# A change to a kernel

A Trainium2 kernel in Tile. Each change is traced through the code before it is run; then its result is given, and at the end why.

## The inputs

From the reference program:

~~~python
D_MODEL = 1024
BATCH = 1
SEQ = 256
DEPTH = 1
CHUNK = 64
Q_BLOCK = 128
MLA_HEADS = 8
Q_LORA = 384
KV_LORA = 256
NOPE_DIM = 64
ROPE_DIM = 32
V_DIM = 64
ROPE_THETA = 10000.0
POOL_WIDTH = 512
POOL_WINDOWS = (2, 4, 8, 16)
N_POOL_GROUPS = len(POOL_WINDOWS)
POOL_GROUP_DIM = POOL_WIDTH // N_POOL_GROUPS
MEM_LEN = 256
MEM_HEADS = 4
MEM_HEAD_DIM = D_MODEL // MEM_HEADS
N_GROUPS = 4
EXPERTS_PER_GROUP = 8
N_EXPERTS = N_GROUPS * EXPERTS_PER_GROUP
EXPERT_FF = 256
TOP_K = 2
EPS = 1e-6
IN_SPLITS = tuple(int(v) for v in np.cumsum([Q_LORA, KV_LORA, ROPE_DIM, POOL_WIDTH, D_MODEL]))
IN_COLS = Q_LORA + KV_LORA + ROPE_DIM + POOL_WIDTH + 2 * D_MODEL
DEPTH_2 = 2
GRID_W = 64
HEAD_DIM = 64
A_Q_HEADS = 8
A_KV_HEADS = 2
A_GROUP = A_Q_HEADS // A_KV_HEADS
B_HEADS = 4
B_V_DIM = 2 * HEAD_DIM
A_WIDTH = A_Q_HEADS * HEAD_DIM
B_WIDTH = B_HEADS * B_V_DIM
A_Q_COLS = A_Q_HEADS * HEAD_DIM
A_KV_COLS = A_KV_HEADS * HEAD_DIM
B_QK_COLS = 2 * B_HEADS * HEAD_DIM
N_BRANCH = 2
def setup_inputs(seed=0):
    out = dict(first_inputs(seed))
    for name, value in second_inputs(seed + 1).items():
        if name != "x":
            out[name + "_2"] = value
    return out
def setup_inputs(seed=0):
    import zlib
    import numpy as np
    out = dict(_drawn_inputs(seed))
    spreads = {}
    factors = {'mix_norm_g': 4.214,
     'q_norm_g': 8.0,
     'kv_norm_g': 7.362,
     'xattn_norm_g': 8.0,
     'mem_norm_g': 7.152,
     'b_router_group': 8.0,
     'b_router_expert': 4.045,
     'final_norm_g': 3.037,
     'ada_b_2': 4.83,
     'norm_g_2': 7.346,
     'qk_g_2': 8.0,
     'lam_p_2': 3.19,
     'subln_g_2': 38.707,
     'b_gate_2': 51.074,
     'final_g_2': 8.304}
    for name, (base, spread) in spreads.items():
        noise = np.random.default_rng([zlib.crc32(name.encode()), seed]).standard_normal(out[name].shape)
        drawn = base * np.exp(spread * noise) if base else spread * noise
        out[name] = __import__('jax').numpy.asarray(drawn.astype(out[name].dtype))
    for name, factor in factors.items():
        out[name] = (out[name] * factor).astype(out[name].dtype)
    return out
~~~

## The kernel

This version passes the check below. Parts that the changes do not touch are left out, as marked.

~~~python
import math
from contextlib import ExitStack
import numpy as np
import concourse.bass as bass
import concourse.tile as tile
from concourse import mybir
from concourse.bass import ds
F32 = mybir.dt.float32
F32R = mybir.dt.float32r
I32 = mybir.dt.int32
AF = mybir.ActivationFunctionType
ALU = mybir.AluOpType
AX = mybir.AxisListType
PSUM = bass.MemoryType.PSUM
P = 128
D = 1024
S = 256
NT = 2
KD = D // P
EPS = 1e-6
NEG = -1.0e30
FF = 2816
FB = 256
NFB = FF // FB
DEPTH2 = 2
CAP = 32
MIX_S4 = 9
MOE_URG = 300
MOE_R0 = 2
MOE_WX = 3
MOE_SP = 2
MOE_T = 0
MOE_WP = 2
# ... lines 34 to 40 stand in the diff
N_RAW = 4
N_HI = 8
LAG = 2
def _constants():
    c = {}
    p = np.arange(P)
    c["ident"] = np.eye(P, dtype=np.float32)
    c["ones"] = np.ones((P, P), np.float32)
    tri = (p[:, None] < p[None, :]).astype(np.float32)
    iota = np.broadcast_to(np.arange(CAP, dtype=np.float32), (P, CAP))
    down = np.broadcast_to(np.arange(8, 0, -1, dtype=np.float32), (P, 8))
    blk = np.zeros((P, NGRP, 32), np.float32)
    for j in range(NGRP):
        blk[p, j, EPG * j + p // CAP] = 1.0
    c["moe"] = np.concatenate([tri, iota, blk.reshape(P, -1), down], axis=1)
    mq = np.zeros((2, S), np.float32)
    mk = np.zeros((2, S), np.float32)
    mq[0, 0:64] = 1.0
# ... lines 59 to 64 left out
    for g, w in enumerate((2, 4, 8, 16)):
# ... lines 66 to 89 left out
def _kp(w):
    k, n = w.shape
    return w.reshape(k // P, P, n).transpose(1, 0, 2).reshape(P, -1)
# ... lines 93 to 123 left out
COL_OFF, NCOL = _offsets([(n, _COLW[n]) for n, _ in _COLS])
ROW_OFF, NROW = _offsets([(n, w) for n, w, _ in _ROWS])
ROW_W = {n: w for n, w, _ in _ROWS}
class Piece:
    __slots__ = ("key", "kind", "n", "src", "off", "raw", "hi", "lo", "tag", "t_load", "t_hi", "place")
    def __init__(self, key, kind, n, src):
        self.key, self.kind, self.n, self.src = key, kind, n, src
        self.off = self.raw = self.hi = self.lo = self.tag = None
        self.t_load = self.t_hi = -LAG
    def half(self, i):
        if self.tag is None and len(self.place[0]) == 2:
            return self.place[0][i]
        raw = self.place[0][0] if self.tag is None else self.raw
        return raw[:, i * 512:(i + 1) * 512]
class Stream:
    def __init__(self, K, order):
        self.K = K
        self.rec = order is None
        self.order = [] if order is None else order
        self.pos = self.i_dma = self.i_hi = self.i_lo = self.clock = 0
        self.live = {"raw": 0, "hi": 0, "lo": 0}
        self.cap = {"raw": N_RAW, "hi": N_HI, "lo": N_HI}
        self.hold = math.inf
        self.extra = []
        self.deferred = []
        self.ada_done = {}
    def _load(self, p, tag):
        K = self.K
        p.tag, p.t_load = tag, self.clock
        if tag is None:
            p.place = self.extra.pop(0)
            n = PIECE // len(p.place[0])
            for i, x in enumerate(p.place[0]):
                K.nc.sync.dma_start(x, K.piece_ap(p)[:, i * n:(i + 1) * n])
        else:
            self.live[tag] += 1
            p.raw = K.wpool.tile([P, PIECE], F32, name="w", tag=tag, bufs=self.cap[tag])
            K.nc.sync.dma_start(p.raw[:, : p.n], K.piece_ap(p))
    @staticmethod
    def _halves(p):
        return [slice(c, min(c + 512, p.n)) for c in range(0, p.n, 512)]
    def _hi(self, p):
        K = self.K
        self.live["hi"] += 1
        p.t_hi = self.clock
        p.hi = K.wpool.tile([P, PIECE], F32R, name="whi", tag="hi", bufs=N_HI)
        for sl in self._halves(p):
            K.nc.scalar.activation(p.hi[:, sl], p.raw[:, sl], AF.Copy)
    def _lo(self, p):
        K = self.K
        self.live["lo"] += 1
        p.lo = K.wpool.tile([P, PIECE], F32R, name="wlo", tag="lo", bufs=N_HI)
        for sl in self._halves(p):
            K.nc.vector.tensor_sub(p.lo[:, sl], p.raw[:, sl], p.hi[:, sl].bitcast(F32))
        self.live[p.tag] -= 1
        p.raw = None
    def pump(self, upto=-1, raw=N_RAW):
        if self.rec:
            return
        order, live, cap = self.order, self.live, dict(self.cap, raw=raw)
        moved = True
        while moved:
            moved = False
            while self.i_lo < self.i_hi:
                p = order[self.i_lo]
                must = self.i_lo <= upto
                if self.i_lo >= self.hold and p.kind != "R" and not must:
                    break
                if p.kind == "S":
                    if live["lo"] >= cap["lo"] or not must and self.clock - p.t_hi < LAG:
                        break
                    self._lo(p)
                elif p.kind == "A":
                    if not must and self.clock - p.t_load < LAG:
                        break
                    self._ada(p)
                self.i_lo += 1
                moved = True
            while self.i_hi < self.i_dma:
                p = order[self.i_hi]
                if p.kind == "S":
                    if self.i_hi >= self.hold and self.i_hi > upto:
                        break
                    if live["hi"] >= cap["hi"] or live["lo"] >= cap["lo"] or self.i_hi > upto and self.clock - p.t_load < LAG:
                        break
                    self._hi(p)
                self.i_hi += 1
                moved = True
            while self.i_dma < len(order):
                p = order[self.i_dma]
                tags = ["raw", "hi", "lo"] if p.kind == "R" and self.i_lo >= self.i_dma else ["raw"]
                tag = next((x for x in tags if live[x] < cap[x]), None)
                if tag is None and not (p.kind == "R" and self.extra):
                    break
                self._load(p, tag)
                self.i_dma += 1
                moved = True
    def hold_after(self, n):
        if not self.rec:
            at = [i for i, p in enumerate(self.order) if i >= self.pos and p.kind == "S"]
            self.hold = at[n] if n < len(at) else math.inf
    def _run_deferred(self, force=None):
        keep = []
        for due, name, fn in self.deferred:
            if due <= self.clock or name == force:
                fn()
            else:
                keep.append((due, name, fn))
        self.deferred = keep
    def get(self, key, kind, n, src):
        self.clock += 1
        if self.rec:
            p = Piece(key, kind, n, src)
            self.order.append(p)
            self._load(p, "raw")
            if kind == "S":
                self._hi(p)
                self._lo(p)
            return p
        while self.order[self.pos].kind == "A":
            self.pump(self.pos)
            self.pos += 1
        p = self.order[self.pos]
        assert p.key == key, (p.key, key)
        self.pump(self.pos)
        self._run_deferred()
        assert p.kind == "R" or p.lo is not None
        self.pos += 1
        return p
    def done(self, *ps):
        for p in ps:
            if p.kind == "S":
                self.live["hi"] -= 1
                self.live["lo"] -= 1
            elif p.tag is not None:
                self.live[p.tag] -= 1
            elif p.place[1]:
                self.extra.append(p.place)
            p.raw = p.hi = p.lo = None
        self.pump()
    def _ada(self, p):
        _, l, m, i = p.key
        self.K.ada_piece(l, m, i, p.raw)
        self.live[p.tag] -= 1
        p.raw = None
        if i == KD - 1:
            self.deferred.append((self.clock + 2, (l, m), lambda: self.K.ada_finish(l, m)))
    def ada_need(self, l, m):
        if (l, m) not in self.ada_done:
            if self.rec:
                self.order.append(Piece(("need", l, m), "N", 0, None))
                for i in range(KD):
                    p = Piece(("ada", l, m, i), "A", PIECE, None)
                    self._load(p, "raw")
                    self._ada(p)
            else:
                at = next((i for i, p in enumerate(self.order) if p.key == ("ada", l, m, KD - 1)))
                if self.i_lo <= at:
                    self.pump(at)
            self._run_deferred((l, m))
        return self.ada_done[(l, m)]
def _ada_src(l, m, i):
    return lambda inp: inp["ada_w_2"][l][i * P:(i + 1) * P, m * D:(m + 1) * D]
def plan(order):
    seq = [p for p in order if p.kind != "N"]
    need = {}
    n = 0
    for p in order:
        if p.kind == "N":
# ... lines 293 to 295 left out
    first = next(i for i, p in enumerate(seq) if p.key[0] == "ffn")
    moe = next(i for i, p in enumerate(seq) if p.kind == "R")
    vecs = sorted(need)
    at = []
    early = vecs[:ADA_EARLY]
    k = 0
    tot = KD * len(early)
    for l, m in early:
        for i in range(KD):
            at.append((8 + (moe - 16 - 8) * (k + 1) / tot, (l, m, i)))
# ... lines 306 to 308 left out
    tot = KD * len(late)
    k = 0
    for l, m in late:
        for i in range(KD):
            at.append((first + 12 + (end - first - 12) * (k + 1) / tot, (l, m, i)))
            k += 1
    cap = len(seq)
    for i in reversed(range(len(at))):
        l, m, q = at[i][1]
        cap = min(cap, need[(l, m)] - 8 - (KD - 1 - q), at[i][0])
        at[i] = (cap, at[i][1])
    out = []
    j = 0
    for i, p in enumerate(seq):
        while j < len(at) and at[j][0] <= i:
            l, m, q = at[j][1]
            out.append(Piece(("ada", l, m, q), "A", PIECE, _ada_src(l, m, q)))
            j += 1
        out.append(Piece(p.key, p.kind, p.n, p.src))
# ... lines 328 to 330 left out
class Kernel:
    def __init__(self, ctx, tc, aps, order, stop=None):
# ... lines 333 to 336 left out
        self.wpool = e(tc.tile_pool(name="wpool", bufs=1))
        self.psum = e(tc.tile_pool(name="psum", bufs=1, space=PSUM))
        self._tags = {}
        self.S = Stream(self, order)
# ... lines 341 to 344 left out
    def piece_ap(self, p):
        if self.S.rec:
            return self.a["w"][0: P * p.n].rearrange("(p n) -> p n", p=P)
        if p.kind == "R":
            return self.a["wm"][p.off][:, : p.n]
        return self.a["w"][p.off: p.off + P * p.n].rearrange("(p n) -> p n", p=P)
    def ct(self, shape, dt=F32, name="c", tag=None, bufs=1):
        return self.cpool.tile(shape, dt, name=name, tag=tag or name, bufs=bufs)
    def ps(self, tag, name="ps"):
        bufs = {"acc": 4, "mm": 2, "tr": 2}[tag]
        return self.psum.tile([P, 512], F32, name=name, tag=tag, bufs=bufs)
    def load(self, dst, src):
        self.tc.keep_in_program_order(self.nc.scalar.dma_start(dst, src))
    def row(self, dst, name, off=0, n=None, pin=True):
        n = ROW_W[name] if n is None else n
# ... lines 360 to 365 left out
    def mm3(self, out, xh, xl, wh, wl, start, stop):
        mm = self.nc.tensor.matmul
        mm(out, lhsT=xh, rhs=wh, start=start, stop=False)
        mm(out, lhsT=xh, rhs=wl, start=False, stop=False)
        mm(out, lhsT=xl, rhs=wh, start=False, stop=stop)
# ... lines 371 to 393 left out
    def ss(self, dst, src, scale=1.0):
        junk = self.ct([P, 512], mybir.dt.bfloat16, name="junk")
# ... lines 396 to 406 left out
    def split_T(self, hi, lo, src, gain=None):
        A, V = self.nc.scalar, self.nc.vector
        if gain is None:
            A.activation(hi, src, AF.Copy)
            V.tensor_sub(lo, src, hi.bitcast(F32))
        else:
            A.activation(hi, src, AF.Identity, scale=gain)
            V.scalar_tensor_tensor(lo, src, gain, hi.bitcast(F32), op0=ALU.mult, op1=ALU.subtract)
    def transpose_split(self, hi, lo, src, kts, t, k0=0):
        for b in range(0, kts, 4):
            n = min(4, kts - b)
            o = self.ps("tr")
# ... lines 419 to 421 left out
            sl = (slice(None), slice(k0 + b, k0 + b + n), slice(t * P, (t + 1) * P))
            self.split_T(hi[sl], lo[sl], ov)
    def defer(self, n, fn):
        self._later.append([n, fn])
    def tick(self):
        due = []
        for x in self._later:
            x[0] -= 1
            if x[0] <= 0:
                due.append(x)
# ... lines 432 to 438 left out
    def dense(self, name, hi, lo, kt, width, src, evac, cb=512, tag="acc", outer=None, mid=None, pre=None, post=None):
# ... lines 440 to 442 left out
        else:
            groups = [([b], b == 0 and mid is not None or b == nb - 1 and post is not None) for b in range(nb)]
        for gi, (blocks, out) in enumerate(groups):
            last = gi == len(groups) - 1
            parts = []
            for b in blocks:
                n = min(cb, width - b * cb)
                per = min(kt, PIECE // n)
                parts += [(b, n, g, min(per, kt - g)) for g in range(0, kt, per)]
            got, outs = {}, {}
            steps = [(t, q) for t in range(NT) for q in parts] if out else [(t, q) for q in parts for t in range(NT)]
            for si, (t, (b, n, g, gn)) in enumerate(steps):
                if (b, g) not in got:
                    sl = (g * P, (g + gn) * P, b * cb, b * cb + n)
                    got[b, g] = self.S.get((name, b, g), "S", gn * n,
                                           lambda inp, sl=sl: _kp(src(inp)[sl[0]:sl[1], sl[2]:sl[3]]))
# ... lines 459 to 462 left out
                for k in range(gn):
                    sk = (slice(None), g + k, slice(t * P, (t + 1) * P))
                    self.mm3(o, hi[sk], lo[sk], p.hi[:, k * n:(k + 1) * n], p.lo[:, k * n:(k + 1) * n],
                             g + k == 0, g + k == kt - 1)
                if last and post is not None and si == len(steps) - 1:
                    post(0)
                if g + gn == kt:
                    evac(t, b, o)
                    if pre is not None:
                        pre(t, b)
                if t == 1:
                    self.S.done(p)
                if gi == 0 and mid is not None and t == 0 and (b, n, g, gn) == parts[-1]:
# ... lines 476 to 480 left out
    def run(self, gen):
        for _ in gen:
# ... lines 483 to 494 left out
    def ada_piece(self, l, m, i, raw):
        V = self.nc.vector
        if i == 0:
            self.ada_acc = self.ct([P, D], name="adaacc", bufs=2)
        acc = self.ada_acc
        c = self.c_act[:, i:i + 1]
        for sl in (slice(0, 512), slice(512, D)):
            if i == 0:
                V.tensor_scalar(acc[:, sl], raw[:, sl], c, None, op0=ALU.mult)
            else:
                V.scalar_tensor_tensor(acc[:, sl], raw[:, sl], c, acc[:, sl], op0=ALU.mult, op1=ALU.add)
        self.ada_accs[(l, m)] = acc
    def ada_finish(self, l, m):
        nc = self.nc
        acc = self.ada_accs.pop((l, m))
        if m % 3 == 2:
            r = self.ct([P, D], name="growt", tag="grow", bufs=3)
            self.row(r, "ada_b", (l * 9 + m) * D, D)
            for h in range(2):
                o = self.ps("tr")
                nc.tensor.matmul(o, lhsT=self.ones, rhs=acc[:, h * 512:(h + 1) * 512], start=True, stop=True)
                nc.vector.tensor_add(r[:, h * 512:(h + 1) * 512], r[:, h * 512:(h + 1) * 512], o)
        else:
            r = self.ct([P, KD], name="acolt", tag="acol", bufs=6)
            o = self.ps("tr")
            for k in range(KD):
                nc.tensor.matmul(o[:, k: k + 1], lhsT=acc[:, k * P:(k + 1) * P], rhs=self.ones[:, 0:1],
                                 start=True, stop=True)
            nc.vector.tensor_add(r, o[:, :KD], self.gcol("ada_b", (l * 9 + m) * 8, 8))
# ... lines 524 to 526 left out
        self.S.ada_done[(l, m)] = r
    def xs_tile(self, dt=F32, name="xs"):
        return self.cpool.tile([P, D], dt, name=name, tag="xs", bufs=2)
    def gain_row(self, name, pin=True):
        r = self.ct([P, D], name="growt", tag="grow", bufs=3)
        self.row(r, name, pin=pin)
        return r
    def build(self):
# ... lines 535 to 537 left out
        self.h = [self.ct([P, D], name=f"h{t}") for t in range(NT)]
        self.cst = self.ct([P, 256], name="cst")
        self.ident, self.ones = self.cst[:, 0:128], self.cst[:, 128:256]
        self.cols = self.ct([P, NCOL], name="cols")
        self.xh = self.ct([P, KD, S], F32R, name="xh")
        self.xl = self.ct([P, KD, S], F32R, name="xl")
        self.ada_accs = {}
        self.c_act = self.ct([P, 8], name="c_act")
# ... lines 546 to 549 left out
        self.S.pump(raw=2)
# ... lines 551 to 553 left out
        self.S.pump()
# ... lines 555 to 559 left out
        for f in (self.mixer, self.cross_moe, self.block2):
            norm = f(norm)
            if self.stop == f.__name__ or norm is None:
                break
        self.flush()
        if norm is not None and not isinstance(norm, NormOut):
# ... lines 566 to 569 left out
    def mixer(self, nrm):
# ... lines 571 to 573 left out
        with self.phase("mix1") as pool:
            def s4(shape, dt=F32, name="s4"):
                return pool.tile(shape, dt, name=name, tag="s4", bufs=12)
            def pt(shape, name="pt"):
                return pool.tile(shape, F32, name=name, tag="pt", bufs=4)
            kvrow = pt([P, 256], "kvrow")
            qrow = pt([P, 384], "qrow")
            self.row(kvrow, "kv_norm_g")
            self.row(qrow, "q_norm_g")
            pos = self.ct([P, 2], I32, name="pos")
            invf = self.ct([P, 16], name="invf")
            self.load(pos, a["pos"])
            self.load(invf, a["invf"])
            cs = self.ct([P, 2, 2, 16], name="cs")
            rs = nrm.rs
            def tables():
                posf = self.small(2)
                V.tensor_copy(posf, pos)
                ang = self.ct([P, 2, 16], name="ang")
                for t in range(NT):
                    V.tensor_scalar(ang[:, t], invf, posf[:, t: t + 1], None, op0=ALU.mult)
                kk = self.ct([P, 2, 16], name="kk")
# ... lines 596 to 615 left out
            kvT = [s4([P, 2, S], F32R, name="kvT") for _ in range(2)]
            qnT = [s4([P, 3, S], F32R, name="qnT") for _ in range(2)]
# ... lines 618 to 633 left out
            self.run(self.dense("w_kv", self.xh, self.xl, 8, 288, lambda i: w_in(i)[:, 384:672], kvz_ev, cb=288,
                                mid=lambda: nrm.post(1)))
            tables()
            self.run(self.dense("w_q", self.xh, self.xl, 8, 384, lambda i: w_in(i)[:, 0:384], qz_ev, cb=384))
            kc = [s4([P, 8, 96], name="kc") for _ in range(2)]
# ... lines 639 to 652 left out
            pw = pt([P, 4, P], "pw")
# ... lines 654 to 658 left out
            for t in range(NT):
                kr = kvz[:, t, 256:288].unsqueeze(1)
                o = self.ct([P, 2, 1, 16], name="ro", bufs=2)
                rope(kr, t, 1, o[:, 0], o[:, 1])
                V.tensor_copy(kc[t][:, :, 64:96], kr.to_broadcast([P, 8, 32]))
            self.run(self.dense("w_u", self.xh, self.xl, 8, 512, lambda i: w_in(i)[:, 672:1184], u_ev))
            self.flush()
            self.run(self.dense("kv_up", kvT[0], kvT[1], 2, 1024, lambda i: i["w_kv_up"][0], kv_ev))
            qc = [s4([P, 8, 96], name="qc") for _ in range(2)]
            def q_ev(t, b, o):
                V.tensor_scalar(qc[t][:, 4 * b:4 * b + 4, :], o.rearrange("p (h c) -> p h c", h=4), rq[t], None, op0=ALU.mult)
                tmp = pt([P, 2, 4, 16])
# ... lines 671 to 673 left out
            for gp in range(2):
                o = self.ps("acc")
# ... lines 676 to 681 left out
            ga = [s4([P, D], name=f"ga{t}") for t in range(NT)]
            gb = [s4([P, D], name=f"gb{t}") for t in range(NT)]
# ... lines 684 to 694 left out
            poolT = [s4([P, 4, S], F32R, name="poolT") for _ in range(2)]
            def pool_y():
                for gp in range(2):
                    o = self.ps("acc")
# ... lines 699 to 705 left out
            self._filler = [
                self.dense("w_gb", self.xh, self.xl, 8, 1024, lambda i: w_in(i)[:, 2208:3232], gate_ev(gb)),
                self.dense("w_pb", poolT[0], poolT[1], 4, 1024, lambda i: i["w_pool_branch"][0], pb_ev),
                self.dense("w_ga", self.xh, self.xl, 8, 1024, lambda i: w_in(i)[:, 1184:2208], gate_ev(ga)),
# ... lines 710 to 714 left out
            def head_T(half):
                for src, m in ((qc, 0), (kc, 1)):
                    x = s4([98, 4, S], name="qkT")
                    qkT.append(x)
# ... lines 719 to 721 left out
                        o = self.ps("tr")
# ... lines 723 to 729 left out
            def scores(hp):
# ... lines 731 to 741 left out
                p0, p1 = pt([P, 2, P], "p0"), pt([P, 2, S], "p1")
# ... lines 743 to 750 left out
            def values(hp, p0, p1, rc):
                pTs = []
                for jj in range(2):
                    o = self.ps("tr")
                    self.tr(o[:, 0:P], p0[:, jj])
                    self.tr(o[:, P:2 * P], p1[:, jj, 0:P])
                    self.tr(o[:, 2 * P:3 * P], p1[:, jj, P:S])
                    pT = pt([P, 3, P], "pT")
                    if jj == 0:
                        V.tensor_copy(pT, o[:, : 3 * P].rearrange("p (j c) -> p j c", j=3))
                    else:
                        A.activation(pT, o[:, : 3 * P].rearrange("p (j c) -> p j c", j=3), AF.Copy)
                    pTs.append(pT)
                self.fill(1)
                ov = self.ps("tr")
                for jj in range(2):
                    hd = 2 * hp + jj
                    pT = pTs[jj]
                    T.matmul(ov[:, jj * 128: jj * 128 + 64], lhsT=pT[:, 0], rhs=vv[:, 0, hd], start=True, stop=True)
                    T.matmul(ov[:, jj * 128 + 64: jj * 128 + 128], lhsT=pT[:, 1], rhs=vv[:, 0, hd], start=True, stop=False)
                    T.matmul(ov[:, jj * 128 + 64: jj * 128 + 128], lhsT=pT[:, 2], rhs=vv[:, 1, hd], start=False, stop=True)
                rv = rc.rearrange("p (t j) -> p j t", t=2).unsqueeze(3).to_broadcast([P, 2, 2, 64])
                V.tensor_tensor(OO[:, :, 2 * hp:2 * hp + 2, :].rearrange("p t j d -> p j t d"),
                                ov[:, :256].rearrange("p (j t d) -> p j t d", j=2, t=2), rv, op=ALU.mult)
# ... lines 775 to 777 left out
            for hp in range(4):
# ... lines 779 to 782 left out
                values(hp, *p)
                self.fill(2)
            OT = [s4([P, 4, S], F32R, name="OT") for _ in range(2)]
# ... lines 786 to 792 left out
            yT = lambda t: self.transpose_split(self.xh, self.xl, ga[t], KD, t)
            self.run(self.dense("w_ab", OT[0], OT[1], 4, 1024, lambda i: i["w_attn_branch"][0], ab_ev, outer=2, post=yT))
            nxt = NormGain(self, "xattn_norm_g")
            self.run(self.dense("w_mo", self.xh, self.xl, 8, 1024, lambda i: i["w_mix_out"][0], self.res_ev(0.5),
# ... lines 797 to 799 left out
    def res_ev(self, f):
        def ev(t, b, o):
            d = self.h[t][:, b * 512:(b + 1) * 512]
            self.nc.vector.scalar_tensor_tensor(d, o, f, d, op0=ALU.mult, op1=ALU.add)
        return ev
# ... lines 805 to 807 left out
    def cross(self, nrm, pool):
        nc, a = self.nc, self.a
        A, V, T = nc.scalar, nc.vector, nc.tensor
        def s8(shape, dt=F32, name="s8"):
            return pool.tile(shape, dt, name=name, tag="s8", bufs=6)
        def pt(shape, name="pt"):
            return pool.tile(shape, F32, name=name, tag="pt", bufs=5)
        mem = s8([P, 2, D], name="mem")
# ... lines 816 to 818 left out
        mT = [s8([P, KD, S], F32R, name="mT") for _ in range(2)]
        mrs = [None, None]
        rs = nrm.rs
        mkT = s8([P, KD, S], name="mkT")
        mv = s8([P, 2, D], name="mv")
        def mem_T(t):
# ... lines 825 to 828 left out
            mrs[t] = self.rstd(st, D)
            self.defer(1, lambda: self.transpose_split(mT[0], mT[1], mem[:, t], KD, t))
        def to_T(dst, src, t, b):
            o = self.ps("tr")
# ... lines 833 to 835 left out
        def T_ev(dst, r, blk):
            def f(t, b, o):
                k = pt([P, 512], "zT")
# ... lines 839 to 845 left out
        qT = s8([P, KD, S], name="qT")
        def proj(b):
            sl = slice(b * 512, (b + 1) * 512)
            sv = slice(D + b * 512, D + (b + 1) * 512)
            return [
                self.dense(f"w_xq{b}", self.xh, self.xl, 8, 512, lambda i: i["w_xq"][0][:, sl], T_ev(qT, rs, b),
# ... lines 852 to 862 left out
        OO = s8([P, 2, 4, S], name="OO")
        def scores(hp, t):
# ... lines 865 to 873 left out
            p = pt([P, 2, S], "p")
# ... lines 875 to 877 left out
            rc = self.small(2, "rc")
            V.reciprocal(rc, mx[:, 2:4])
            return p, rc
        def values(hp, t, p, rc):
            o = self.ps("tr")
            for u in range(2):
                for k in range(2):
                    self.tr(o[:, (2 * u + k) * P:(2 * u + k + 1) * P], p[:, u, k * P:(k + 1) * P])
            pT = pt([P, 2, 2, P], "pT")
            V.tensor_copy(pT, o.rearrange("p (u k c) -> p u k c", u=2, k=2))
            self.fill(1)
            ov = self.ps("tr")
            for u in range(2):
                hd = 2 * hp + u
                for k in range(2):
                    T.matmul(ov[:, u * S:(u + 1) * S], lhsT=pT[:, u, k], rhs=mv[:, k, hd * S:(hd + 1) * S],
                             start=(k == 0), stop=(k == 1))
            V.tensor_tensor(OO[:, t, 2 * hp:2 * hp + 2], ov.rearrange("p (u c) -> p u c", u=2),
                            rc.unsqueeze(2).to_broadcast([P, 2, S]), op=ALU.mult)
        nxt = NormGain(self, "ffn_norm_g")
        n = 128 + CAP + 256 + 8
        m = self.ct([P, n + KD * 36 + 36], name="mcst")
        nxt.cst, nxt.wr, nxt.br = m[:, :n], m[:, n:n + KD * 36].rearrange("p (k n) -> p k n", k=KD), m[:, n + KD * 36:n + KD * 36 + 36]
        self.load(nxt.cst, a["moe"])
        self.load(nxt.wr, a["w_router"].rearrange("(k p) n -> p k n", p=P))
        self.row(nxt.br, "b_router")
        self.fill(2)
        for t in range(NT):
            p = scores(0, t)
            self.fill(2)
            values(0, t, *p)
            self.fill(1)
# ... lines 910 to 930 stand in the diff
            for k in range(4):
                self.tr(o[:, k * P:(k + 1) * P], src[:, (4 * hp + k) * P:(4 * hp + k + 1) * P])
            sl = (slice(None), slice(4 * hp, 4 * hp + 4), slice(t * P, (t + 1) * P))
# ... lines 934 to 959 stand in the diff
    def moe(self, nrm, pool):
        nc, a, S_ = self.nc, self.a, self.S
        A, V, T = nc.scalar, nc.vector, nc.tensor
        E = 32
        if True:
            def one(shape, dt=F32, name="m", bufs=1):
                return pool.tile(shape, dt, name=name, tag=name, bufs=bufs)
            def x8(shape, dt=F32, name="x8"):
                return pool.tile(shape, dt, name=name, tag="s8", bufs=6)
            def pt(shape, name):
                return pool.tile(shape, F32, name=name, tag="pt", bufs=5)
            cst, wr, br = nrm.cst, nrm.wr, nrm.br
            tri, iota = cst[:, 0:128], cst[:, 128:128 + CAP]
            down = cst[:, 128 + CAP + 256:]
            blk = cst[:, 128 + CAP:128 + CAP + 256].rearrange("p (j e) -> p j e", j=NGRP)
            xf = [self.ct([P, 4, P], name="xf", bufs=2) for _ in range(2)]
            ws = [x8([P, 2, PIECE], name="w") for _ in range(MOE_WX)]
            xnT = x8([P, KD, S], name="xnT")
            ex = [([self.ct([P, D], name="adaacc", bufs=2)], True) for _ in range(2)]
            ex.append(([x.rearrange("p k c -> p (k c)") for x in xf], True))
            ex += [([self.ct([P, D], name="wgrow", tag="grow", bufs=3)], False) for _ in range(2)]
            ex += [([w[:, i]], n == 0) for n, w in enumerate(ws) for i in range(2)]
            ex += [([pt([P, 512], "wpt") for _ in range(2)], False) for _ in range(MOE_WP)]
            S_.extra += ex
            S_.pump()
            trr, onr = one([P, P], F32R, name="trr"), one([P, P], F32R, name="onr")
            A.activation(trr, tri, AF.Copy)
            A.activation(onr, self.ones, AF.Copy)
            xn, rs = nrm.xs, nrm.rs
            G = x8([P, 2, E, CAP], F32R, name="G")
            cw = one([P, 2, E + 1], name="cw")
            cwo = one([P, 2, E], name="cwo")
            msk = one([P, 2, E], F32R, name="msk")
            rts = [one([P, 128], name="rt", bufs=2) for _ in range(NT)]
            def route(t):
                lgo = self.ps("mm")
                for b in range(2):
                    o = self.ps("tr")
                    for k in range(4):
                        kt = 4 * b + k
                        self.tr(o[:, k * P:(k + 1) * P], xn[t][:, kt * P:(kt + 1) * P])
                    A.activation(xnT[:, 4 * b:4 * b + 4, t * P:(t + 1) * P], o.rearrange("p (k c) -> p k c", k=4), AF.Copy)
                for k in range(KD):
                    T.matmul(lgo[:, :36], lhsT=xnT[:, k, t * P:(t + 1) * P], rhs=wr[:, k], start=(k == 0), stop=(k == KD - 1))
                w = rts[t]
                lg, sel, ex = w[:, 0:36], w[:, 36:44], w[:, 44:76].rearrange("p (g e) -> p g e", g=4)
# ... lines 1006 to 1016 left out
                V.tensor_tensor(ex, lg[:, 4:36].rearrange("p (g e) -> p g e", g=4),
                                ohg.unsqueeze(2).to_broadcast([P, 4, 8]), op=ALU.mult)
                V.tensor_reduce(sel, ex.rearrange("p g e -> p e g"), axis=AX.X, op=ALU.add)
# ... lines 1020 to 1036 left out
            hi = [self.xh.rearrange("p k s -> p (k s)")[:, t * D:(t + 1) * D] for t in range(NT)]
            lo = [self.xl.rearrange("p k s -> p (k s)")[:, t * D:(t + 1) * D] for t in range(NT)]
# ... lines 1039 to 1049 left out
            def split(t, b):
                sl = slice(b * 512, (b + 1) * 512)
                A.activation(hi[t][:, sl], xn[t][:, sl], AF.Copy)
                V.tensor_sub(lo[t][:, sl], xn[t][:, sl], hi[t][:, sl].bitcast(F32))
            for _ in range(MOE_R0):
# ... lines 1055 to 1067 left out
                o = self.ps("tr")
# ... lines 1069 to 1080 left out
            def gather(q):
                x = x8([P, KD, 2 * P], name="xg")
                xg.append(x)
                es, gs = slice(8 * q, 8 * q + 8), slice(q * 256, (q + 1) * 256)
# ... lines 1085 to 1087 left out
                def mm(o, k2, t):
                    for kk in range(2):
                        c = (2 * k2 + kk) * P
                        ok = o[:, kk * 256:(kk + 1) * 256]
                        T.matmul(ok, lhsT=hi[t][:, c:c + P], rhs=Gr[:, t, gs], start=(t == 0 and kk == 0), stop=False)
                        T.matmul(ok, lhsT=lo[t][:, c:c + P], rhs=Gr[:, t, gs], start=False, stop=(t == 1 and kk == 1))
# ... lines 1094 to 1100 left out
                if q == 0:
                    o = [self.ps("acc", "xg") for _ in range(4)]
# ... lines 1103 to 1116 left out
                        o = self.ps("tr")
# ... lines 1118 to 1122 left out
            def slot_weights(q):
                o = self.ps("tr")
# ... lines 1125 to 1129 left out
                js = slice(2 * q, 2 * q + 2)
# ... lines 1131 to 1136 left out
            GT = x8([P, NGRP, S], F32R, name="GT")
            def g_T(j2):
                o = self.ps("tr")
# ... lines 1140 to 1143 left out
            acc = [[self.ps("acc", f"macc{t}{b}") for b in range(2)] for t in range(NT)]
            def combine(j, yh, yl, bs=(0, 1)):
                for b in bs:
                    for t in range(NT):
                        for i, y in enumerate((yh, yl)):
                            T.matmul(acc[t][b], lhsT=GT[:, j, t * P:(t + 1) * P], rhs=y[:, b * 512:(b + 1) * 512],
                                     start=(j == 0 and i == 0), stop=(j == NGRP - 1 and i == 1))
            def src(j, h, kind, k, b=0):
                def f(i):
                    out = []
                    for e in range(EPG * j + 2 * h, EPG * j + 2 * h + 2):
                        if kind == "gu":
                            out += [i["w_exp_gate"][0, e][k * P:(k + 1) * P], i["w_exp_up"][0, e][k * P:(k + 1) * P]]
                        else:
                            out.append(i["w_exp_down"][0, e][k * P:(k + 1) * P, b * 512:(b + 1) * 512])
# ... lines 1159 to 1161 left out
            for j in range(NGRP):
                gu = self.ps("mm")
                for k in range(KD):
                    for h in range(2):
                        p = S_.get(("gu", j, k, h), "R", PIECE, src(j, h, "gu", k))
                        for e in (2 * h, 2 * h + 1):
                            c = (j % 2) * P + e * CAP
                            T.matmul(gu[e * CAP:(e + 1) * CAP, :], lhsT=xg[j // 2][:, k, c:c + CAP],
                                     rhs=p.half(e % 2), start=(k == 0), stop=(k == KD - 1),
                                     tile_position=(0, e * CAP))
                        S_.done(p)
# ... lines 1173 to 1178 left out
                si = pt([P, FB], name="si")
                A.activation(si, gu[:, :FB], AF.Silu, scale=rss[:, j:j + 1])
                hid = pt([P, FB], name="hid")
# ... lines 1182 to 1184 left out
                o = self.ps("tr")
                for k in range(2):
                    self.tr(o[:, k * P:(k + 1) * P], hid[:, k * P:(k + 1) * P])
                hT = pt([P, 2, P], name="hT")
                V.tensor_copy(hT, o[:, :256].rearrange("p (k c) -> p k c", k=2))
                ys = [self.ps("tr", "y"), self.ps("mm", "y")]
                if j < NGRP - 1:
                    yh, yl = self.xs_tile(F32R, "yh"), self.xs_tile(F32R, "yl")
                else:
                    y = x8([P, 2, D], F32R, name="y")
# ... lines 1195 to 1198 left out
                if j == NGRP - 1:
                    S_.hold_after(MOE_SP)
                for b in range(2):
                    for k, h in ((0, 0), (0, 1), (1, 0), (1, 1)):
                        p = S_.get(("dn", j, k, b, h), "R", PIECE, src(j, h, "dn", k, b))
# ... lines 1204 to 1207 left out
                        S_.done(p)
                    sl = slice(b * 512, (b + 1) * 512)
                    with self.tc.high_priority(MOE_URG if j == NGRP - 1 else 0):
                        A.activation(yh[:, sl], ys[b], AF.Copy)
                        V.tensor_sub(yl[:, sl], ys[b], yh[:, sl].bitcast(F32))
                        if j == NGRP - 1:
                            combine(j, yh, yl, (b,))
                            for t in range(NT):
                                self.res_ev(1.0)(t, b, acc[t][b])
                                fin.pre(t, b)
                if j == OVF_AT:
                    overflow()
            S_.hold = math.inf
            with self.tc.issue_after(fin.last[MOE_T][0]), self.tc.issue_after(fin.last[MOE_T][1]):
                S_.pump()
# ... lines 1223 to 1229 left out
    def overflow(self, xnT, cwo, rs, cnti, pool):
# ... lines 1231 to 1234 left out
        w = [pool.tile([P, 512], F32, name="wo", tag="pt", bufs=5) for _ in range(2)]
        si, hid, hT = (pool.tile([P, FB], F32, name=x, tag="pt", bufs=5) for x in ("si", "hid", "hT"))
        wc = pool.tile([P, 1], F32, name="wc")
        gu, tp = self.ps("mm"), self.ps("tr")
        with self.tc.If(n > CAP):
            with self.tc.For_i(0, NGRP, 1) as j:
                for e in range(EPG):
                    sl = slice((e % 2) * 512, (e % 2 + 1) * 512)
# ... lines 1243 to 1246 left out
                    for t in range(NT):
                        for k in range(KD):
                            if k % 2 == 0:
                                load(k // 2)
                            T.matmul(gu, lhsT=xnT[:, k, t * P:(t + 1) * P], rhs=w[k % 2], start=(k == 0),
                                     stop=(k == KD - 1))
# ... lines 1253 to 1258 left out
                        for b in range(2):
# ... lines 1260 to 1263 left out
                            self.res_ev(1.0)(t, b, gu)
    def res_gate(self, t, b, o, row, f):
        V = self.nc.vector
        tmp = self.ct([P, 512], name="rg", tag="xf", bufs=2)
        sl = slice(b * 512, (b + 1) * 512)
# ... lines 1269 to 1283 left out
    def ffn(self, l, w, nrm, nxt):
        nc, S_ = self.nc, self.S
        A, V, T = nc.scalar, nc.vector, nc.tensor
        with self.phase(f"ffn{l}{w}") as pool:
            i3 = 2 * w
            def gu_src(i):
                def f(inp):
                    sl = slice(i * FB, (i + 1) * FB)
                    return np.concatenate([inp["ffn_wg_2"][l, w][:, sl], inp["ffn_wu_2"][l, w][:, sl]], axis=1)
                return f
            acc = [[self.ps("acc", f"facc{t}{b}") for b in range(2)] for t in range(NT)]
            prod = {}
            def gu_part(o, t, q, p):
                for k in range(2):
                    kt = 2 * q + k
                    sl = (slice(None), kt, slice(t * P, (t + 1) * P))
                    self.mm3(o, self.xh[sl], self.xl[sl], p.hi[:, k * 512:(k + 1) * 512],
                             p.lo[:, k * 512:(k + 1) * 512], kt == 0, kt == KD - 1)
# ... lines 1302 to 1308 left out
            def tp(i, t):
                o = self.ps("tr")
# ... lines 1311 to 1313 left out
                hi = pool.tile([P, 2, P], F32R, name="hTh", tag="hTh", bufs=4)
                lo = pool.tile([P, 2, P], F32R, name="hTl", tag="hTl", bufs=4)
                self.split_T(hi, lo, o[:, :256].rearrange("p (k c) -> p k c", k=2))
                hT[(i, t)] = (hi, lo)
            def down(i, t, ps):
                hi, lo = hT.pop((i, t))
                for k in range(2):
                    for b in range(2):
                        sl = slice(b * 512, (b + 1) * 512)
                        self.mm3(acc[t][b], hi[:, k], lo[:, k], ps[k].hi[:, sl], ps[k].lo[:, sl],
                                 i == 0 and k == 0, i == NFB - 1 and k == 1)
            def dn_get(i):
                return [S_.get(("dn2", l, w, i, k), "S", PIECE,
                               lambda inp, k=k: inp["ffn_wd_2"][l, w][i * FB + k * P:i * FB + (k + 1) * P])
                        for k in range(2)]
            def gu_get(i, q):
                return S_.get(("ffn", l, w, i, q), "S", PIECE, lambda inp: _kp(gu_src(i)(inp)[q * 256:(q + 1) * 256]))
            got, o = {}, {}
            for t in range(NT):
                for i in range(2):
                    o[i, t] = self.ps("mm")
                    for q in range(4):
# ... lines 1336 to 1338 left out
                        if t == 1:
                            S_.done(got[i, q])
# ... lines 1341 to 1349 left out
            S_.done(*p)
            for i in range(2, NFB - 1):
                o = [self.ps("mm") for _ in range(NT)]
                for q in range(4):
# ... lines 1354 to 1358 left out
                    S_.done(p)
# ... lines 1360 to 1363 left out
                S_.done(*p)
            i = NFB - 1
            ps = [gu_get(i, q) for q in range(4)]
            def last(t):
                o = self.ps("mm")
                for q in range(4):
                    gu_part(o, t, q, ps[q])
                    if t == 1:
                        S_.done(ps[q])
# ... lines 1373 to 1380 left out
            row = S_.ada_need(l, 3 * i3 + 2)
            def fin(t):
                for b in range(2):
                    self.res_gate(t, b, acc[t][b], row, 0.5)
# ... lines 1385 to 1388 left out
            S_.done(*p0)
            tp(i, 1)
            down(i, 1, p1)
            S_.done(*p1)
# ... lines 1393 to 1395 left out
    def mix2(self, l, nrm, nxt):
        nc, a, S_ = self.nc, self.a, self.S
        A, V, T = nc.scalar, nc.vector, nc.tensor
        lam_init = 0.8 - 0.6 * float(np.exp(-0.3 * l))
        with self.phase(f"mix2{l}") as pool:
            def s4(shape, dt=F32, name="s4"):
                return pool.tile(shape, dt, name=name, tag="s4", bufs=MIX_S4)
            def pt(shape, name="pt"):
                return pool.tile(shape, F32, name=name, tag="pt", bufs=MIX_PT)
# ... lines 1405 to 1409 left out
            dist = pt([P, 512], "dist")
# ... lines 1411 to 1413 left out
            lp = pt([P, 256], "lp")
# ... lines 1415 to 1422 left out
            def tables():
# ... lines 1424 to 1427 left out
                neg = pt([P, 128], "neg")
# ... lines 1429 to 1435 left out
                lt = pt([P, 2, 64], "lt")
# ... lines 1437 to 1446 left out
                o = self.ps("tr")
# ... lines 1448 to 1450 left out
            def d_ev(t, b, o):
                z = pt([P, 512], "z")
                A.activation(z, o, AF.Copy, scale=1.0 if b else SC)
                to_T(kdT if b else qdT, z, t)
            self.run(self.dense(("qkd", l), self.xh, self.xl, 8, 1024, lambda i: w_in(i)[:, 768:1792], d_ev, outer=2,
# ... lines 1456 to 1461 left out
            st = [one([P, 4, 10], name="st10", bufs=2) for _ in range(NT)]
            def rope(out, o, n, t, j):
                ov = o.rearrange("p (h a u b) -> p h a u b", h=n, a=2, u=2)
                tmp = pt([P, n * 64], "rtmp")
# ... lines 1466 to 1473 left out
                sq = pt([P, n * 64], "sq")
# ... lines 1475 to 1478 left out
            def qa_ev(t, b, o):
                z = pt([P, 512], "zqa")
                rope(z, o, 8, t, 0)
                to_T(qaT, z, t)
            def ka_ev(t, b, o):
                A.activation(va[:, t], o[:, 128:256], AF.Copy)
                z = pt([P, 128], "zka")
# ... lines 1486 to 1489 left out
                kd2 = pt([P, 2, 2, 64], "kdup")
# ... lines 1491 to 1494 left out
            ga = [s4([P, D], name=f"ga{t}") for t in range(NT)]
            gb = [s4([P, D], name=f"gb{t}") for t in range(NT)]
# ... lines 1497 to 1515 left out
            self._filler = [
                self.dense(("vd", l), self.xh, self.xl, 8, 512, lambda i: w_in(i)[:, 1792:2304], vd_ev),
                self.dense(("qa", l), self.xh, self.xl, 8, 512, lambda i: w_in(i)[:, 0:512], qa_ev),
                self.dense(("ka", l), self.xh, self.xl, 8, 256, lambda i: w_in(i)[:, 512:768], ka_ev, cb=256),
# ... lines 1520 to 1535 left out
                o = self.ps("tr")
# ... lines 1537 to 1565 left out
                ov = self.ps("tr")
# ... lines 1567 to 1581 left out
                o = self.ps("tr")
# ... lines 1583 to 1605 left out
                ov = self.ps("tr")
# ... lines 1607 to 1671 left out
        sl = slice(b * 512, (b + 1) * 512)
# ... lines 1673 to 1681 left out
class NormFirst(NormGain):
# ... lines 1683 to 1694 left out
    def post(self, t):
        K = self.K
        for b in range(2):
            o = K.ps("tr")
            for k in range(4):
                kt = 4 * b + k
                K.tr(o[:, k * P:(k + 1) * P], K.h[t][:, kt * P:(kt + 1) * P])
            xf = K.ct([P, 4, P], name="xf", tag="xf", bufs=2)
# ... lines 1703 to 1727 left out
class NormMod:
# ... lines 1729 to 1746 left out
    def post(self, t):
# ... lines 1748 to 1752 left out
        for b in range(2):
            o = K.ps("tr")
            for k in range(4):
                kt = 4 * b + k
                K.tr(o[:, k * P:(k + 1) * P], xs[:, kt * P:(kt + 1) * P])
            xf = K.ct([P, 4, P], name="xf", tag="xf", bufs=2)
            for k in range(4):
                kt = 4 * b + k
# ... lines 1761 to 1765 left out
            hi = K.xh[:, 4 * b:4 * b + 4, t * P:(t + 1) * P]
            lo = K.xl[:, 4 * b:4 * b + 4, t * P:(t + 1) * P]
# ... lines 1768 to 1782 left out
        sl = slice(b * 512, (b + 1) * 512)
# ... lines 1784 to 1842 left out
def kernel(**inputs):
    from concourse.bass_utils import run_bass_kernel_spmd
    _, order, _ = _build(None)
# ... lines 1846 to 1848 left out
~~~

## The check

Each version is built for the chip and then run in the instruction-level simulator with its race detector on. The run must end, and the outputs must be finite and agree with the reference within bounds. A version can fail by a data race, a semaphore race, a deadlock, NaN or inf, wrong values, a read of memory that it has not written, or a refusal by the build. The simulator fills memory that was never written with NaN and refuses most reads of bytes that still belong to an earlier tile. Tile gives a tile its slot at its first write; tiles of one tag take their slots in the order in which the code first writes them, while other ready work may be reordered; a deadlock over slots is found when the kernel is built.

## Change 1, to the kernel above

~~~diff
--- before.py
+++ after.py
@@ -34,7 +34,7 @@
 MOE_RP = 100
 MIX_PT = 6
 URGENT = 30
-OVF_AT = 0
+OVF_AT = 1
 NGRP = 8
 EPG = 4
 PIECE = 1024
@@ -910,21 +910,18 @@
         self.fill_all()
         self.flush()
         wo = {}
-        def xo_get(q, b):
-            wo[q, b] = self.S.get(("w_xo", q, b), "S", PIECE,
-                                  lambda i: _kp(i["w_xo"][0][q * 256:(q + 1) * 256, b * 512:(b + 1) * 512]))
-        def part(t, b, kh, o):
-            for q in (2 * kh, 2 * kh + 1):
-                if t == 0:
-                    xo_get(q, b)
-                p = wo[q, b]
-                for k in range(2):
-                    kt = 2 * q + k
-                    sk = (slice(None), kt, slice(t * P, (t + 1) * P))
-                    sl = slice(k * 512, (k + 1) * 512)
-                    self.mm3(o, self.xh[sk], self.xl[sk], p.hi[:, sl], p.lo[:, sl], kt == 0, kt == KD - 1)
-                if t == 1:
-                    self.S.done(p)
+        def part(t, b, q, o):
+            if (q, b) not in wo:
+                wo[q, b] = self.S.get(("w_xo", q, b), "S", PIECE,
+                                      lambda i: _kp(i["w_xo"][0][q * 256:(q + 1) * 256, b * 512:(b + 1) * 512]))
+            p = wo[q, b]
+            for k in range(2):
+                kt = 2 * q + k
+                sk = (slice(None), kt, slice(t * P, (t + 1) * P))
+                sl = slice(k * 512, (k + 1) * 512)
+                self.mm3(o, self.xh[sk], self.xl[sk], p.hi[:, sl], p.lo[:, sl], kt == 0, kt == KD - 1)
+            if t == 1:
+                self.S.done(p)
         def oT(hp, t):
             o = self.ps("tr")
             src = OO[:, t].rearrange("p h c -> p (h c)")
@@ -934,26 +931,31 @@
             self.split_T(self.xh[sl], self.xl[sl], o.rearrange("p (k c) -> p k c", k=4))
         p = scores(1, 0)
         oT(0, 0)
-        acc = [self.ps("acc", "xo") for _ in range(2)]
-        for b in range(2):
-            part(0, b, 0, acc[b])
+        oT(0, 1)
+        acc = [[self.ps("acc", "xo") for _ in range(2)] for _ in range(NT)]
+        for q in range(2):
+            for t in range(NT):
+                part(t, 0, q, acc[t][0])
         values(1, 0, *p)
         p = scores(1, 1)
         oT(1, 0)
-        oT(0, 1)
+        for q in range(2):
+            for t in range(NT):
+                part(t, 1, q, acc[t][1])
+        values(1, 1, *p)
         for b in range(2):
-            part(0, b, 1, acc[b])
-            self.res_ev(1.0)(0, b, acc[b])
+            for q in (2, 3):
+                part(0, b, q, acc[0][b])
+            self.res_ev(1.0)(0, b, acc[0][b])
             nxt.pre(0, b)
-        values(1, 1, *p)
-        oT(1, 1)
+            if b == 0:
+                oT(1, 1)
         def tail():
             for b in range(2):
-                o = self.ps("acc", "xo")
-                for kh in range(2):
-                    part(1, b, kh, o)
+                for q in (2, 3):
+                    part(1, b, q, acc[1][b])
                     yield
-                self.res_ev(1.0)(1, b, o)
+                self.res_ev(1.0)(1, b, acc[1][b])
                 nxt.pre(1, b)
         nxt.tail = tail()
         return nxt
~~~

### Trace

1. Hunks in order.
 - `OVF_AT = 0` becomes 1: `overflow()` is traced after expert group j=1. It touches tag `pt` (`w` twice, `si`, `hid`, `hT`), one `mm` bank and one `tr` bank.
 - `part(t, b, kh, o)` becomes `part(t, b, q, o)`: one weight piece per call, fetched on first use, `done` at t == 1. It touches stream tags `raw`, `hi`, `lo`.
 - The body of the second head pair: `oT(0, 1)` moves up, four `acc` tiles replace two, and t=0 and t=1 are interleaved for q=0,1.
 - `tail()` does only q=2,3 for t=1, on the accumulators already open.

2. Does `oT(0, 1)` read unwritten data? It reads `OO[:, 1]`, columns 0..511, which are heads 0 and 1 of t=1. These come from `values(0, t, *p)` in the loop before. `fill_all()` stands before, so earlier readers of `xh` are traced already. `oT(1, 0)` follows `values(1, 0)`, and `oT(1, 1)` follows `values(1, 1)`. The tail reads `xh` at t=1, kt 4..7, after `oT(1, 1)`. Each read has its writer.

3. PSUM accumulation. `kt == 0` occurs once per accumulator, at q=0,k=0, and `kt == KD - 1` at q=3,k=1. Each of the four tiles is a whole bank, `[P, 512]` F32. The PSUM page of the Trainium skill says a first matmul clears bits over its own bank and quadrants, so the interleaved groups in different banks leave each other alone. Operands and dtypes of `mm3` are unchanged.

4. `acc` slots. First writes go acc[0][0], acc[1][0], acc[0][1], acc[1][1], four slots in all. Which tag `scores` uses is left out. If it is `acc`, its tile is released after the softmax reads it, before or while the later ones are first written, so nothing circular appears. acc[1][0] and acc[1][1] stay open until the tail; `route` uses `mm` and `tr`. The tail still yields four times, and its call sites are left out.

5. Piece keys. The recorded order is (0,0),(1,0),(0,1),(1,1),(2,0),(3,0),(2,1),(3,1), produced by the same code in both passes, so `assert p.key == key` holds. The lambda captures `q` and `b` of its own call of `part`, so the sources are right.

6. How many pieces stay live when `cross` returns? In the old code all eight w_xo pieces were fetched at t=0 and given back at t=1 in the tail, so `hi` and `lo` were 8 of 8. Now (0,0),(1,0),(0,1),(1,1) are done inside `cross`, and only (2,0),(3,0),(2,1),(3,1) remain: `hi` 4, `lo` 4.

7. What does the stream do with the freed slots? In `pump`, `tags = ["raw", "hi", "lo"] if p.kind == "R" and self.i_lo >= self.i_dma else ["raw"]`. At `get` of (3,1), `must` forces every w_xo piece through `_hi` and `_lo`, and the raw slots become free. The next pieces are the R pieces of the expert weights. The outer trips let `i_hi` and `i_lo` pass the R pieces and load more of them.
 - Old: raw 4, hi full, lo full: R0..R3 loaded.
 - New: raw 4, hi 4, lo 4: R0..R11 loaded.

8. Then `moe` runs `S_.extra += ex; S_.pump()`, printed without a tail step before it. The list `ex` holds: adaacc 2 (indices 0,1), xf 1 (2), grow 2 (3,4), `ws` 3 × 2 = 6 (5..10), and `wpt` 2 (11,12). That is 13 places, popped from the front. Each `wpt` place is two tiles of tag `pt`, `bufs=5`, so both take four of the five slots.
 - Old: index 11 gets R4+11 = R15, index 12 gets R16.
 - New: index 11 gets R12+11 = R23, index 12 gets R24.
 No place can be recycled earlier, since no R piece has been consumed.

9. When are those consumed? Each group j fetches 8 × 2 = 16 "gu" pieces and 2 × 4 = 8 "dn" pieces. For j=0, gu is R0..R15 and dn is R16..R23; j=1 starts at R24.
 - Old: R15 is the last gu piece and is done before `si`. R16 is held while `si`, `hid`, `hT` are written: 2 + 3 = 5 slots of 5. It fits exactly.
 - New: R23 is the last dn piece of j=0, and R24 the first gu piece of j=1. Both are held when `si` is written: 4 slots taken.

10. Can `si`, `hid`, `hT` of j=0 still get slots? The `wpt` DMAs are traced in the early `pump` of `moe`, so they come first in the tag's order. `si = pt([P, FB], name="si")` takes the fifth slot. `hid = pt([P, FB], name="hid")` needs a sixth. Could `si` be given back first? `hid`'s defining lines 1182 to 1184 are left out, but the printed lines transpose `hid` into `o` and copy into `hT`. Even if `hid` could follow the release of `si`, it would need that release to precede its own write. Silu feeds `hid`, as no other printed use of `si` exists, so `si` is live while `hid` is written.

11. Can a `wpt` slot be freed before that? R23's tiles are released after the "dn" matmuls of b=1. Those belong to the chain `hid` → `self.tr(o..., hid...)` → `V.tensor_copy(hT, ...)` → down products. R24's tiles are released by the gu matmuls of j=1, traced after group 0 and on the same in-order PE stream; that stream stands behind the transposes of `hid`. So `hid` waits for a slot which only work depending on `hid` can release. This is a cycle on every schedule.

12. The tail's dones do not help: they free four `hi` and four `lo` slots, into which R25..R32 go. R23 and R24 are already placed.

13. `OVF_AT = 1`. Overflow wants five `pt` tiles. After j=0 R24 would still hold two, after j=1 none of the initial `wpt` tiles remains. The shift deals with that place, but not with `si` and `hid` inside j=0, which are met earlier.

14. Weighing. Reads, keys, PSUM groups and accumulators close. The `pt` slots do not: the earlier release of four w_xo pieces moves the `wpt` places from R15/R16 to R23/R24, leaving one slot where at least two are needed. The slot cycle at `hid` of j=0 is expected to be found when the kernel is built. The residual doubt is the left-out lines around `hid` and anything hidden that shifts the piece count.

Verdict before the run: it deadlocks (chance of passing: 9 in 100).

### Result

The version deadlocked.

~~~text
DeadlockException: Deadlock detected!
Tile GT_3001 (needed by I-3045, InstActivation from kernel.py::1145) is waiting for a slot of tag 's8' of pool 'cross' (bufs=6); all of that tag's slots are held by G_2771, w_2739, w_2740, w_2741, xg_2952, xnT_2742.
Tile ps_3067 (needed by I-3068, InstMatmult from kernel.py::1094) is waiting for a slot of tag 'tr' of pool 'psum' (bufs=2); all of that tag's slots are held by ps_3040, ps_3057.
Tile hid_3127 (needed by I-3128, InstTensorScalarPtr from kernel.py::1184) is waiting for a slot of tag 'pt' of pool 'cross' (bufs=5); all of that tag's slots are held by si_3125, wpt_2747, wpt_2748, wpt_2749, wpt_2750.
Tile w_3165 (needed by I-3166, InstDMACopy from kernel.py::161) is waiting for a slot of tag 'hi' of pool 'wpool' (bufs=8); all of that tag's slots are held by w_2787, w_2797, w_2865, w_2875, w_3034, w_3038, w_3048, w_3052.
Tile w_3169 (needed by I-3170, InstDMACopy from kernel.py::161) is waiting for a slot of tag 'lo' of pool 'wpool' (bufs=8); all of that tag's slots are held by w_2789, w_2799, w_2867, w_2877, w_3099, w_3103, w_3107, w_3111.
Tile w_3197 (needed by I-3198, InstDMACopy from kernel.py::161) is waiting for a slot of tag 'raw' of pool 'wpool' (bufs=4); all of that tag's slots are held by w_3009, w_3013, w_3017, w_3021.
If the tiles on a line above must be live at the same time, raise bufs= for their tag or give some of them another tag.
  line 1848, in kernel: nc, order, consts = _build(plan(order))
  line 1824, in _build: with tile.TileContext(nc) as tc, ExitStack() as ctx:
~~~

## Trying a fix

Steps 8 to 11 found it: `hid_3127` lacks a `pt` slot beside `si_3125` and `wpt_2747` to `wpt_2750`, which hold R23 and R24. `GT_3001` likewise waits behind `w_2740` and `w_2741`, holding R19..R22. Filling `extra` before spare `hi`/`lo` slots cures both.

~~~diff
--- before.py
+++ after.py
@@ -147,4 +147,5 @@
         self.extra = []
         self.deferred = []
+        self.wide = False
         self.ada_done = {}
     def _load(self, p, tag):
@@ -212,5 +213,5 @@
             while self.i_dma < len(order):
                 p = order[self.i_dma]
-                tags = ["raw", "hi", "lo"] if p.kind == "R" and self.i_lo >= self.i_dma else ["raw"]
+                tags = ["raw", "hi", "lo"] if self.wide and p.kind == "R" and self.i_lo >= self.i_dma else ["raw"]
                 tag = next((x for x in tags if live[x] < cap[x]), None)
                 if tag is None and not (p.kind == "R" and self.extra):
@@ -984,4 +985,6 @@
             ex += [([pt([P, 512], "wpt") for _ in range(2)], False) for _ in range(MOE_WP)]
             S_.extra += ex
+            S_.pump()
+            S_.wide = True
             S_.pump()
             trr, onr = one([P, P], F32R, name="trr"), one([P, P], F32R, name="onr")
~~~

R0..R3 take `raw`, the 13 places take R4..R16, and only then do the eight free `hi` and `lo` slots take R17..R24. The `ws` places that are not recycled hold R11..R14 and `wpt` holds R15 and R16, so `hid` and `GT` get slots in group 0 as before the change. The remaining risk is `OVF_AT = 1`, which keeps `xnT` in `s8` through j=1 and which the deadlock hid; the six slots seem to suffice. Chance of passing: 84 in 100.

The patched version passed the check.

The pass confirms that with the places filled first, both `hid` and GT get slots, and that `OVF_AT = 1` builds with `xnT` kept longer; the patched version was not run on a chip. The patch cures the fault for the check. It gives up only the loading of R4..R11 ahead of `moe`: the early `done` calls stay, and the freed slots fill once the places are taken. No run tested `OVF_AT` alone.

## Why change 1 failed

The deciding rules are `pump`'s order, which tries tags before `extra`, and slot assignment at first write, in tag order. Before the change, w_xo pieces held every `hi` and `lo` slot until the tail, so the places began at R4 without any rule that said so.

The `s8` wait is likely a second cycle; the lines that write GT are left out. GT needs a `w` slot that is not recycled, and after the change group 0's down products have to free it. Those products need `hid` transposed through a `tr` tile, which comes after a `tr` tile that cannot be had while an earlier one is held, likely for GT's copy.

On a chip. The build stops while the instructions are being ordered, so no program exists and nothing reaches a chip.

On a chip. The build stops while the instructions are being ordered, so no program exists and nothing reaches a chip.

The trace in hindsight. The forecast was right, with the right root. Steps 7 to 10 decided it: 12 pieces in tags, 13 places, `wpt` at R23 and R24, and `hid` as the sixth claimant.

Step 11 closes on a false ground: "on the same in-order PE stream". While Tile orders, ready work may move. What holds R24 is tag `mm`, two slots: group 0's `gu` and its `y` are first written before group 1's `gu`, and `y` needs `hid`.

The trace missed the GT wait on `s8`, likely a cycle of its own from the same shift. Reordering the places alone was not run and would likely not do: one `wpt` pair may stay held, as R16's did before the change, but the other pair and the two `w` tiles make five places, and only R12..R15 would be read in time. The patched version restores the old start at R4. Step 10 rested on left-out lines around `hid`, which the result settles. Step 4 left the tag of `scores` open; `acc` is not in the message.

To carry over. When a change moves the point at which stream slots are given back, recount which prefetched piece lands in each borrowed tile. Then check for every tag lending a tile that the piece's last reader does not depend, directly or through another tag, on a later tile of that tag that finds no free slot while the borrowed tiles are held. A dependence alone does no harm while the slots suffice: R16 stayed in its `wpt` pair while `si`, `hid` and `hT` took the other three slots.
